# A change to a kernel

A Trainium2 kernel in Tile. Each change is traced through the code before it is run; then its result is given, and at the end why.

## The inputs

From the reference program:

~~~python
D_MODEL = 1024
BATCH = 1
SEQ = 512
DEPTH = 2
GRID_W = 64
CTX_LEN = 256
N_EVEN = (DEPTH + 1) // 2
N_ODD = DEPTH // 2
EPS = 1e-6
ML_HEADS = 4
ML_DK = 64
ML_DV = 128
ML_CHUNK = 64
SC_WIDTH = D_MODEL // 2
CONV_K = 3
HYB_SIZES = (ML_HEADS * ML_DK, ML_HEADS * ML_DK, ML_HEADS * ML_DV, ML_HEADS * ML_DV, 4 * ML_HEADS, SC_WIDTH, SC_WIDTH, SC_WIDTH)
HYB_IN = sum(HYB_SIZES)
HYB_OUT = ML_HEADS * ML_DV + SC_WIDTH
ATT_HEADS = 16
KV_HEADS = 4
HEAD_DIM = 64
ATT_IN = (ATT_HEADS + 2 * KV_HEADS) * HEAD_DIM
Q_BLOCK = 128
ROPE_THETA = 10000.0
MLP_HIDDEN = 4 * D_MODEL
MEM_LEN = 256
ROPE_THETA_2 = 500000.0
MLA_HEADS = 8
MLA_NOPE = 64
MLA_ROPE = 32
MLA_V = 64
MLA_Q_LORA = 384
MLA_KV_LORA = 256
DIFF_HEADS = 8
DIFF_D = 64
DIFF_ROT = DIFF_D // 4
MEM_HEADS = 4
MEM_HD = 128
N_BRANCH = 3
D_FF = 4 * D_MODEL
DEEPNORM_ALPHA = (2 * DEPTH) ** 0.25
DEEPNORM_BETA = (8 * DEPTH) ** -0.25
LN_EPS = 1e-5
MLA_OUT = MLA_HEADS * MLA_V
DIFF_QK = DIFF_HEADS * 2 * DIFF_D
def setup_inputs(seed=0):
    out = dict(first_inputs(seed))
    for name, value in second_inputs(seed + 1).items():
        if name != "x":
            out[name + "_2"] = value
    return out
def setup_inputs(seed=0):
    import zlib
    import numpy as np
    out = dict(_drawn_inputs(seed))
    spreads = {}
    factors = {'mlstm_norm_g': 5.931,
     'q_norm_g': 8.0,
     'k_norm_g': 8.0,
     'b_gate_2': 8.0,
     'mla_q_norm_2': 8.0,
     'mla_kv_norm_2': 8.0,
     'mla_w_uq_2': 3.527,
     'diff_lambda_2': 5.394,
     'diff_subln_2': 8.0}
    for name, (base, spread) in spreads.items():
        noise = np.random.default_rng([zlib.crc32(name.encode()), seed]).standard_normal(out[name].shape)
        drawn = base * np.exp(spread * noise) if base else spread * noise
        out[name] = __import__('jax').numpy.asarray(drawn.astype(out[name].dtype))
    for name, factor in factors.items():
        out[name] = (out[name] * factor).astype(out[name].dtype)
    return out
~~~

## The kernel

This version passes the check below. Parts that the changes do not touch are left out, as marked.

~~~python
import math
from contextlib import ExitStack
import numpy as np
import concourse.bass as bass
import concourse.tile as tile
from concourse import mybir
F32 = mybir.dt.float32
F32R = mybir.dt.float32r
I32 = mybir.dt.int32
AF = mybir.ActivationFunctionType
ALU = mybir.AluOpType
AX = mybir.AxisListType
PSUM = bass.MemoryType.PSUM
DRAM = bass.MemoryType.DRAM
P = 128
T = 512
TC = 256
TA = T + TC
KB = 8
# ... lines 20 to 30 left out
    def add(name, src, sub, rows, cols):
        kb = (rows[1] - rows[0]) // P
        t[name] = (kb, len(cols), lambda i: _tiles(sub(i[src])[rows[0]:rows[1]][:, cols]))
# ... lines 34 to 51 left out
        for kk in range(2):
            add(f"hv{half}_{kk}", h, l(0), (kk * 512, (kk + 1) * 512), cols)
    for j in range(4):
        for nm, o in (("ho", 1024), ("hgb", 1552), ("hgc", 2064), ("hu", 2576)):
# ... lines 56 to 99 left out
CHUNKS = _chunk_table()
# ... lines 101 to 108 left out
def _vec_table():
# ... lines 110 to 118 left out
        for nm in ("ln1_g", "ln1_b", "ln2_g", "ln2_b"):
# ... lines 120 to 122 left out
    def rows(i, k):
# ... lines 124 to 148 left out
        for pr in range(2):
# ... lines 150 to 185 left out
    for n, (kb, c, f) in CHUNKS.items():
# ... lines 187 to 255 left out
    def __init__(self, X, H, a, b, key, v=0):
        self.X, self.H, self.sl, self.n, self.key, self.v = X, H, slice(a, b), b - a, key, v
    def act(self):
        return self.H[0][:, :, self.sl], self.H[1][:, :, self.sl]
class Kern:
    RAW, SPL = 4, 3
    POOL_LO = 3
# ... lines 263 to 269 left out
        self.done = set()
# ... lines 271 to 274 left out
    def pool(self, es, name, bufs=1, space=None, side=None):
# ... lines 276 to 281 left out
    def t(self, pool, shape, dt=F32, tag=None, bufs=None):
        self.n += 1
        kw = {}
        if bufs is not None:
            kw["bufs"] = bufs
        return pool.tile(shape, dt, tag=tag or f"t{self.n}", name=f"{tag or 't'}_{self.n}", **kw)
    def mm(self, out, lhsT, rhs, start=True, stop=True):
        self.npe += 1
        self.last = self.nc.tensor.matmul(out, lhsT=lhsT, rhs=rhs, start=start, stop=stop, skip_group_check=True)
    def tp(self, out, in_, ident):
# ... lines 292 to 298 left out
    def cs(self, name, a=0, b=None, rows=P):
        o = CST_OFF[name]
        b = CONSTS[name].shape[1] if b is None else b
        return self.cst[:rows, o + a:o + b]
    def split(self, hi, lo, src, eng=None, add=None):
        nc = self.nc
        if add is None:
            nc.scalar.copy(out=hi, in_=src)
            (eng or nc.vector).tensor_tensor(out=lo, in0=src, in1=hi.bitcast(F32), op=ALU.subtract)
        else:
            nc.scalar.activation(out=hi, in_=src, func=AF.Identity, bias=add)
            nc.vector.scalar_tensor_tensor(out=lo, in0=src, scalar=add, in1=hi.bitcast(F32), op0=ALU.add, op1=ALU.subtract)
    def _dma(self, k):
        n = self.order[k]
        kb, c, _ = CHUNKS[n]
# ... lines 314 to 317 left out
    def _split(self, k):
        n = self.order[k]
        kb, c, _ = CHUNKS[n]
# ... lines 321 to 331 left out
        eng = self.nc.gpsimd if self.POOL_LO and self.nsplit % self.POOL_LO == 0 else self.nc.vector
# ... lines 333 to 346 left out
    def weight(self, name):
        assert self.order[self.pos] == name, (self.order[self.pos], name)
        to = self.pos + 1
        seen = 0
        while to < len(self.order) and seen < 1:
            seen += not self.order[to].startswith("ada")
            to += 1
        self.ahead(max(to, self.spos))
        w = self.spl.pop(self.pos)
        self.pos += 1
        return w
    def ada(self, name):
        nc = self.nc
        w = self.weight(name)[0]
        L, j = int(name[3]), int(name.split("_")[1])
        for v in range(2):
# ... lines 363 to 365 left out
            nc.vector.scalar_tensor_tensor(out=junk, in0=w[:, :1024], scalar=0.5, in1=self.sc[:, v, :], op0=ALU.mult, op1=ALU.mult, accum_out=self.mods[:, L, v, j:j + 1])
    def ada_end(self, L, c0, c1):
        for v in range(2):
            if v == 1 and L == 1:
                c1 = min(c1, 2)
            s = slice(8 * c0, 8 * c1)
# ... lines 372 to 376 left out
    def gemm(self, outs, w, c0, n, acts, ks, start=True, stop=True):
        hi, lo = w[0], w[1]
        for i, (kw, ka) in enumerate(ks):
            a, z = start and i == 0, stop and i == len(ks) - 1
            wh, wl = hi[:, kw, c0:c0 + n], lo[:, kw, c0:c0 + n]
            for o, (ah, al) in zip(outs, acts):
                self.mm(o, wh, ah[:, ka, :], start=a, stop=False)
            for o, (ah, al) in zip(outs, acts):
                self.mm(o, wh, al[:, ka, :], start=False, stop=False)
            for o, (ah, al) in zip(outs, acts):
                self.mm(o, wl, ah[:, ka, :], start=False, stop=z)
            yield 3 * C512 * sum(ah.shape[2] for ah, _ in acts) / 512
    def gemm_tok(self, out, ws, act, tsl, k0s, start=True, stop=True):
        ah, al = act
        nw = len(ws)
        for i, (w, k0) in enumerate(zip(ws, k0s)):
            for kw in range(w[2]):
                a = start and i == 0 and kw == 0
                z = stop and i == nw - 1 and kw == w[2] - 1
                self.mm(out, ah[:, k0 + kw, tsl], w[0][:, kw, :], start=a, stop=False)
                self.mm(out, ah[:, k0 + kw, tsl], w[1][:, kw, :], start=False, stop=False)
                self.mm(out, al[:, k0 + kw, tsl], w[0][:, kw, :], start=False, stop=z)
                yield 3 * C512 * w[3] / 512
    @staticmethod
    def run(g):
        for _ in g:
            pass
    def weave(self, A, G, ratio):
        cost = [0.0, 0.0]
        gens = [A, G]
        blocked = [None, None]
        alive = [True, True]
        while any(alive):
            if blocked[0] in self.done:
                blocked[0] = None
            if blocked[1] in self.done:
                blocked[1] = None
            want = 0 if cost[0] * ratio <= cost[1] else 1
            for who in (want, 1 - want):
                if alive[who] and blocked[who] is None:
                    break
            else:
                raise RuntimeError(f"stuck {blocked} {alive}")
            try:
                r = next(gens[who])
                if isinstance(r, tuple):
                    if r[1] not in self.done:
                        blocked[who] = r[1]
                else:
                    cost[who] += r
# ... lines 427 to 445 stand in the diff
        for j in range(tt // P):
            self.mm(ps[:, w * j:w * (j + 1)], acc[:, j * P:(j + 1) * P], ind)
    def meanvar(self, ps, n, d, eps):
        v = self.t(self.sm, [P, 32], F32, tag="var", bufs=2)[:, :n]
        self.nc.vector.tensor_scalar(out=v, in0=ps, scalar1=1.0 / d, scalar2=eps, op0=ALU.mult, op1=ALU.add)
        return v
    def bcast(self, ps, r, n):
        for j in range(n):
            self.mm(ps[:, j * P:(j + 1) * P], r[:, j:j + 1].to_broadcast([P, P]), self.cs("ident"))
    def tmp(self, wk, n, tag="tmp", bufs=4):
        return self.t(wk, [P, T], tag=tag, bufs=bufs)[:, :n]
    def rms_stats(self, s, pp, wk):
        nc = self.nc
        acc = self.tmp(wk, s.n, "acc", 2)
        for b in range(KB):
            if b == 0:
                nc.scalar.activation(out=acc, in_=s.X[:, b, s.sl], func=AF.Square)
            else:
                q = self.tmp(wk, s.n)
                nc.scalar.activation(out=q, in_=s.X[:, b, s.sl], func=AF.Square)
                nc.vector.tensor_tensor(out=acc, in0=acc, in1=q, op=ALU.add)
        st = self.t(pp, [P, 512], tag="st", bufs=2)
        self.colsum(st, acc, s.n)
        return self.rsqrt(self.meanvar(st[:, :s.n // P], s.n // P, 1024, 1e-6), s.n // P)
    def rms_apply(self, s, r, A, B, pp, wk):
        bc = self.t(pp, [P, 512], tag="st", bufs=2)
        self.bcast(bc, r, s.n // P)
        for b in range(KB):
            x = self.tmp(wk, s.n)
            self.nc.vector.scalar_tensor_tensor(out=x, in0=s.X[:, b, s.sl], scalar=A[:, b:b + 1], in1=bc[:, :s.n], op0=ALU.mult, op1=ALU.mult)
            self.split(s.H[0][:, b, s.sl], s.H[1][:, b, s.sl], x, add=B[:, b:b + 1])
    def rms_cols(self, wk, L, which):
        A = self.t(wk, [P, 2, 8], tag="A")
        c = 24 * which
        for v in range(2):
            if v == 1 and L == 1 and which:
                continue
            self.nc.vector.scalar_tensor_tensor(out=A[:, v, :], in0=self.mods[:, L, v, c + 8:c + 16], scalar=1.0, in1=self.vec(f"n{which + 1}g{L}", 0, 8), op0=ALU.add, op1=ALU.mult)
        return [(A[:, v, :], self.mods[:, L, v, c:c + 8]) for v in range(2)]
    def ln_part(self, s, g, b_, pp, wk, out=None):
# ... lines 486 to 491 left out
        st = self.t(pp, [P, 512], tag="st", bufs=2)
        self.colsum(st, acc, n)
        mu = self.meanvar(st[:, :n // P], n // P, 1024, 0.0)
        bc = self.t(pp, [P, 512], tag="st", bufs=2)
        self.bcast(bc, mu, n // P)
        acc2 = self.tmp(wk, n, "acc", 2)
        for b in range(KB):
            x = X[:, b, s.sl]
            nc.vector.tensor_tensor(out=x, in0=x, in1=bc[:, :n], op=ALU.subtract)
            q = acc2 if b == 0 else self.tmp(wk, n)
            nc.scalar.activation(out=q, in_=x, func=AF.Square)
            if b:
                nc.vector.tensor_tensor(out=acc2, in0=acc2, in1=q, op=ALU.add)
        st = self.t(pp, [P, 512], tag="st", bufs=2)
        self.colsum(st, acc2, n)
        r = self.rsqrt(self.meanvar(st[:, :n // P], n // P, 1024, 1e-5), n // P)
        bc = self.t(pp, [P, 512], tag="st", bufs=2)
        self.bcast(bc, r, n // P)
        for b in range(KB):
            x = X[:, b, s.sl]
            y = self.tmp(wk, n)
            nc.vector.scalar_tensor_tensor(out=y, in0=x, scalar=g[:, b:b + 1], in1=bc[:, :n], op0=ALU.mult, op1=ALU.mult)
            nc.vector.tensor_scalar(out=x, in0=y, scalar1=b_[:, b:b + 1], scalar2=None, op0=ALU.add)
            if out is None:
                self.split(s.H[0][:, b, s.sl], s.H[1][:, b, s.sl], x)
            elif b % 4 == 3:
                nc.sync.dma_start(out=out[:, b - 3:b + 1, s.sl], in_=X[:, b - 3:b + 1, s.sl])
    def block(self, w, c0, ks, streams, src, pp):
        outs = [self.t(pp, [P, 512], tag="p" + s.key, bufs=self.mmb[s.key])[:, :s.n] for s in streams]
        self.run(self.gemm(outs, w, c0, P, [src(s) for s in streams], ks))
        return list(zip(streams, outs))
    def proj8(self, name, ks, src, full, parts, pp, evac, after):
        for n in range(4):
            for s, o in self.block(self.weight(f"{name}{n}"), 0, ks, full, src, pp):
# ... lines 526 to 532 left out
    def mlp(self, n1, n2, L, full, parts, pp, wk, nk, evac, after, mid=None):
# ... lines 534 to 538 left out
        def up(e, j, w, streams):
            for s, o in self.block(w, 0, ks8, streams, Stream.act, pp):
                hh, hl = hid[e][s.key]
# ... lines 542 to 578 left out
        self.sm = self.pool(ctx, "small")
# ... lines 580 to 590 left out
        self.H = tuple(self.t(Hp, [P, KB, T], F32R, tag=f"H{x}") for x in "hl")
# ... lines 592 to 610 left out
    def layer0(self, es, er):
        nc = self.nc
        Hx, Hc = self.H, self.Hc
        bgp = self.bgp = self.pool(es, "bg")
        self.sc = self.t(bgp, [P, 2, 1024], tag="sc")
        with ExitStack() as e1:
# ... lines 617 to 621 left out
            C = self.t(sp, [P, KB, TC], tag="ctx")
            X = self.t(sp, [P, KB, T], tag="x")
# ... lines 624 to 641 left out
            S = (Stream(C, Hc, 0, TC, "c", 1), Stream(X, Hx, 0, T, "x", 0))
# ... lines 643 to 674 left out
        X = self.X = self.t(xc, [P, KB, T], tag="X")
        C = self.C = self.t(xc, [P, KB, TC], tag="C")
        nc.sync.dma_start(out=C, in_=self.a["ctxT"])
        nc.sync.dma_start(out=X, in_=self.a["xT"])
        S = (Stream(C, Hc, 0, TC, "c", 1), Stream(X, Hx, 0, T, "x", 0))
        nk = self.pool(es, "nrm")
        pp = self.pool(es, "ps1", bufs=2, space=PSUM)
# ... lines 682 to 703 left out
    def mixer(self, es, Hx, Hc):
        nc = self.nc
        pm = self.pool(es, "mix")
        pp = self.pool(es, "psm", bufs=2, space=PSUM)
# ... lines 708 to 714 left out
        gp = self.t(rp, [P, 6, 4, 36], tag="gp")
# ... lines 716 to 722 left out
        ident = self.cs("ident")
        ks = [(i, i) for i in range(KB)]
# ... lines 725 to 731 left out
        for nm, dst, sc in (("hq", q, 0.125), ("hk", k, 1.0)):
# ... lines 733 to 740 left out
        for half in range(2):
            ws = [self.weight(f"hv{half}_0"), self.weight(f"hv{half}_1")]
            for i, (act, sl) in enumerate(tok):
# ... lines 744 to 748 left out
                if half == 0:
                    tp = self.t(pp, [P, 512], tag="ms")
# ... lines 751 to 796 left out
    def mlstm(self, es, e_rows, rp, pm, pp, q, kz, va, ktm, gp, og):
        nc = self.nc
        ident, rev, negi = self.cs("ident"), self.cs("rev"), self.cs("negi")
        R = 36
        row = lambda tag: self.t(rp, [R, TA], tag=tag)
        A_, B_, C_, D_, E_, M_ = (row("r" + c) for c in "abcdem")
        def rows(dst, kind, bias):
# ... lines 804 to 842 left out
        qs = (A_, M_, C_, E_, B_)
# ... lines 844 to 864 left out
        st = self.t(pm, [P, 2, 5, 2, 129], tag="st")
# ... lines 866 to 882 left out
        def fin(c, hs):
            sq = self.t(pm, [P, P], tag="sqj", bufs=1)
            ss = self.t(self.sm, [P, 4], tag="ss", bufs=2)
            for h in range(4):
                nc.scalar.activation(out=sq, in_=hs[:, h, :], func=AF.Square, accum_out=ss[:, h:h + 1])
            r = self.rsqrt(self.meanvar(ss, 4, 128, 1e-6), 4)
            nc.gpsimd.tensor_tensor(out=hs, in0=hs, in1=r.rearrange("p (h o) -> p h o", o=1).to_broadcast([P, 4, P]), op=ALU.mult)
            yield 1
            ps = self.t(pp, [P, 512], tag="ms")
            for h in range(4):
                self.tp(ps[:, h * P:(h + 1) * P], hs[:, h, :], ident)
            ov = og[:, :, c * P:(c + 1) * P]
            nc.vector.tensor_tensor(out=ov, in0=ps.rearrange("p (h n) -> p h n", h=4), in1=ov, op=ALU.mult)
            yield 1
        pend = None
        for c in range(6):
            S = self.t(pp, [P, 512], tag="S", bufs=1)
# ... lines 900 to 904 left out
            for d in range(2):
# ... lines 906 to 908 left out
                mask = self.cs(("maskf", "maskb")[d]).rearrange("p (o n) -> p o n", o=1).to_broadcast([P, 4, P])
# ... lines 910 to 928 left out
                nm = self.t(pp, [P, 2, 512], tag="nm", bufs=1)
                for h in range(4):
                    pr, i = h // 2, h % 2
# ... lines 932 to 954 left out
    def softmax(self, S, out, scale, ssum):
        nc = self.nc
        nm = self.t(self.sm, [P, 2], tag="nm", bufs=4)
        nc.vector.tensor_reduce(out=nm[:, 0:1], in_=S, axis=AX.XY if len(S.shape) == 3 else AX.X, op=ALU.max, negate=True)
        b = nm[:, 0:1]
        if scale != 1.0:
            nc.vector.tensor_scalar(out=nm[:, 1:2], in0=b, scalar1=scale, scalar2=None, op0=ALU.mult)
            b = nm[:, 1:2]
        nc.scalar.activation(out=out, in_=S, func=AF.Exp, bias=b, scale=scale, accum_out=ssum)
    def transposed(self, pp, src, n, hi, lo):
        ps = self.t(pp, [P, 512], tag="t")
        for i in range(n):
            self.tp(ps[:, i * P:(i + 1) * P], src[:, i * P:(i + 1) * P], self.cs("ident"))
        self.split(hi, lo, ps[:, :n * P].rearrange("p (a b) -> p a b", a=n))
# ... lines 969 to 974 left out
    def rope(self, wk, ps, n, cos, sin, mask, dst):
        nc = self.nc
        t1 = self.t(wk, [P, T], tag="rp1", bufs=1)[:n]
        t2 = self.t(wk, [P, T], tag="rp2", bufs=1)[:n]
        nc.vector.stream_shuffle(out=t2, in_=ps, mask=mask)
        nc.vector.tensor_tensor(out=t1, in0=ps, in1=cos, op=ALU.mult)
        nc.gpsimd.tensor_tensor(out=t2, in0=t2, in1=sin, op=ALU.mult)
        nc.vector.tensor_tensor(out=dst, in0=t1, in1=t2, op=ALU.add)
    def layer1_kv(self, ea):
        nc = self.nc
        Hx, Hc = self.H, self.Hc
        kv = self.pool(ea, "kv")
        K2 = self.K2 = self.t(kv, [P, 4, TA], F32R, tag="K2")
        K3 = self.K3 = self.t(kv, [P, 4, TA], F32R, tag="K3")
        V = self.V = self.t(kv, [P, 6, 4, P], F32R, tag="V")
        tab = self.tab = self.t(kv, [P, 2, T], tag="tab")
        g8 = self.g8 = self.t(kv, [P, 1], tag="g8")
        nc.sync.dma_start(out=tab, in_=self.a["axial"])
        nc.vector.tensor_scalar(out=g8, in0=self.vec("qg"), scalar1=0.125, scalar2=None, op0=ALU.mult)
        mask = [i ^ 16 for i in range(32)]
        if True:
            with ExitStack() as e1:
                xp = self.pool(e1, "xin1")
                pp = self.pool(e1, "psk", bufs=2, space=PSUM)
                self.more(e1, 1, "ak", "av")
                self.mark("l1 kv")
                kfs = []
                ws = [self.weight(f"ak{j}") for j in range(2)]
                wv = [self.weight(f"av{j}") for j in range(2)]
                for j in range(2):
                    kfs.append((self.t(xp, [P, TA], tag="kf", bufs=2), self.t(xp, [P, TA], tag="ksq", bufs=2)))
                def kproj(j, act, d):
                    o = self.t(pp, [P, 512], tag="px")[:, :d.stop - d.start]
                    self.run(self.gemm([o], ws[j], 0, P, [act], [(k, k) for k in range(KB)]))
                    nc.scalar.copy(out=kfs[j][0][:, d], in_=o)
                    nc.scalar.activation(out=kfs[j][1][:, d], in_=o, func=AF.Square)
                def vproj(i):
                    act, sl = tok[i]
                    o = self.t(pp, [P, 512], tag="px")
                    self.run(self.gemm_tok(o[:, :256], wv, act, sl, [0, 4]))
                    o4 = o[:, :256].rearrange("p (h d) -> p h d", h=4)
                    self.split(V[:, i, :, 0:64], V[:, i, :, 64:128], o4)
                tok = [(Hc, slice(0, P)), (Hc, slice(P, 2 * P))] + [(Hx, slice(i * P, (i + 1) * P)) for i in range(4)]
                for j in range(2):
                    kproj(j, Hc, slice(0, TC))
                vproj(0)
                vproj(1)
                for j in range(2):
                    kproj(j, Hx, slice(TC, TA))
                def kprep(j):
                    kf, sq = kfs[j]
                    st = self.t(pp, [P, 512], tag="st", bufs=2)
                    self.colsum(st, sq, TA, self.cs("ind2"))
                    r = self.rsqrt(self.meanvar(st[:, :12], 12, 64, 1e-6), 12)
                    bc = [self.t(pp, [P, 512], tag="st", bufs=2), self.t(pp, [P, 512], tag="bc", bufs=1)]
                    rx = self.t(xp, [P, 12, 64], tag="rx", bufs=1)
                    nc.scalar.copy(out=rx, in_=r.rearrange("p (h o) -> p h o", o=1).to_broadcast([P, 12, 64]))
                    yield
                    for i in range(6):
                        b = bc[i >= 2]
                        i0 = i if i < 2 else i - 2
                        self.mm(b[:, i0 * P:(i0 + 1) * P], rx[:, 2 * i:2 * i + 2, :].rearrange("p h o -> p (h o)"), self.cs("ident"))
                    kg = self.vec("kg")
                    nc.vector.scalar_tensor_tensor(out=kf[:, :TC], in0=kf[:, :TC], scalar=kg, in1=bc[0][:, :TC], op0=ALU.mult, op1=ALU.mult)
                    nc.vector.scalar_tensor_tensor(out=kf[:, TC:], in0=kf[:, TC:], scalar=kg, in1=bc[1], op0=ALU.mult, op1=ALU.mult)
                    self.rope(xp, kf[:, TC:], P, tab[:, 0, :], tab[:, 1, :], mask, kf[:, TC:])
                    for i in range(2):
                        s, hd = slice(64 * i, 64 * i + 64), 2 * j + i
                        o_ = slice(64 - 64 * i, 128 - 64 * i)
                        nc.scalar.copy(out=K2[s, hd, :], in_=kf[s, :])
                        nc.scalar.copy(out=K2[o_, hd, :], in_=kf[s, :])
                        for d, e in ((s, nc.vector), (o_, nc.gpsimd)):
                            e.tensor_tensor(out=K3[d, hd, :], in0=kf[s, :], in1=K2[s, hd, :].bitcast(F32), op=ALU.subtract)
                    yield
                gens = [kprep(0), kprep(1)]
                for i in range(2, 6):
                    vproj(i)
                    next(gens[(i - 2) // 2])
    def layer1_att(self, ea):
        nc = self.nc
        Hx, K2, K3, V, tab, g8 = self.H, self.K2, self.K3, self.V, self.tab, self.g8
        mask = [i ^ 16 for i in range(32)]
        if True:
            op = self.pool(ea, "o1")
            O = (self.t(op, [P, KB, T], F32R, tag="Oh"), self.t(op, [P, KB, T], F32R, tag="Ol"))
# ... lines 1060 to 1167 stand in the diff
        X = self.X = self.t(xp, [P, KB, T], tag="X")
        nc.sync.dma_start(out=X, in_=self.xd)
        with ExitStack() as e2:
            nk = self.pool(e2, "nrm1")
            pp = self.pool(e2, "ps2", bufs=6, space=PSUM)
            self.more(e2, 3, "aout")
            AB = self.rms_cols(self.cp, 1, 1)
            full = [Stream(X, Hx, 0, T, "x")]
            parts = [Stream(X, Hx, 0, 256, "x"), Stream(X, Hx, 256, 512, "x")]
# ... lines 1177 to 1182 stand in the diff
    def layer1_mlp(self, es):
        nc = self.nc
        X, H = self.X, self.H
        with self.er1:
            pp = self.pool(es, "ps3", bufs=6, space=PSUM)
            wk = self.pool(es, "mlp1")
            self.more(es, 3, "f1_1", "f2_1")
            full = [Stream(X, H, 0, T, "x")]
            parts = [Stream(X, H, 0, 256, "x"), Stream(X, H, 256, 512, "x")]
            def after(s):
                for b in range(KB):
                    self.split(H[0][:, b, s.sl], H[1][:, b, s.sl], X[:, b, s.sl])
            self.mlp("f1", "f2", 1, full, parts, pp, wk, wk, lambda s, n, o, e: self.res1(s, n, o, 40), after, mid=self.second_tables)
            if self.stop == "l1":
                nc.sync.dma_start(out=self.a["out"], in_=X)
    def stack_q(self, q, src):
        nc = self.nc
        for i in range(2):
            s, o_ = slice(64 * i, 64 * i + 64), slice(64 - 64 * i, 128 - 64 * i)
            nc.scalar.copy(out=q[s, i, :], in_=src[s, :])
            nc.vector.tensor_tensor(out=q[o_, i, :], in0=src[s, :], in1=q[s, i, :].bitcast(F32), op=ALU.subtract)
    def second_tables(self):
        nc = self.nc
        with ExitStack() as es:
            wk = self.pool(es, "tab")
            pi = self.t(wk, [P, T], I32, tag="pi")
            pf = self.t(wk, [P, T], tag="pf")
            a = self.t(wk, [P, T], tag="a")
            kk = self.t(wk, [P, T], tag="kk")
            u = self.t(wk, [P, T], tag="u")
            o = self.t(wk, [P, 4, T], tag="o")
            nc.sync.dma_start(out=pi, in_=self.a["pos"].to_broadcast([P, T]))
# ... lines 1215 to 1217 left out
            c2 = float(np.float32(1.9340515136718750e-03))
            c3 = 2 * math.pi - c1 - c2
            ts = nc.vector.tensor_scalar
            for i in range(2):
                ts(out=a, in0=pf, scalar1=self.cs("inv", 2 * i, 2 * i + 1), scalar2=None, op0=ALU.mult)
                ts(out=kk, in0=a, scalar1=1.0 / (2 * math.pi), scalar2=None, op0=ALU.mult)
                ts(out=kk, in0=kk, scalar1=magic, scalar2=None, op0=ALU.add)
                ts(out=kk, in0=kk, scalar1=-magic, scalar2=None, op0=ALU.add)
                for c in (c1, c2, c3):
                    nc.vector.scalar_tensor_tensor(out=a, in0=kk, scalar=-c, in1=a, op0=ALU.mult, op1=ALU.add)
                for ph in range(2):
                    if ph == 1:
                        ts(out=a, in0=a, scalar1=math.pi / 2, scalar2=None, op0=ALU.add)
                    for sgn, op in ((1.0, ALU.is_gt), (-1.0, ALU.is_lt)):
                        ts(out=u, in0=a, scalar1=sgn * math.pi, scalar2=-sgn * 2 * math.pi, op0=op, op1=ALU.mult)
                        nc.vector.tensor_tensor(out=a, in0=a, in1=u, op=ALU.add)
                    ts(out=u, in0=a, scalar1=3.1415925, scalar2=-3.1415925, op0=ALU.min, op1=ALU.max)
                    nc.scalar.activation(out=o[:, 2 * i + 1 - ph, :], in_=u, func=AF.Sin)
                ts(out=o[:, 2 * i + 1, :], in0=o[:, 2 * i + 1, :], scalar1=self.cs("inv", 2 * i + 1, 2 * i + 2), scalar2=None, op0=ALU.mult)
            ts(out=o[:, 2, :], in0=o[:, 2, :], scalar1=self.cs("inv", 4, 5), scalar2=self.cs("inv", 5, 6), op0=ALU.mult, op1=ALU.add)
            nc.sync.dma_start(out=self.tabs, in_=o)
    def second(self, L):
        nc = self.nc
        H = self.H
        ks = [(k, k) for k in range(KB)]
        with ExitStack() as es:
            with ExitStack() as ep:
                pp = self.pool(ep, "pss", bufs=2, space=PSUM)
                newO = lambda p: [self.t(p, [P, 4, T], F32R, tag=f"O{x}") for x in "hl"]
                er = ep.enter_context(ExitStack())
                with ExitStack() as e1:
                    mp = self.pool(e1, "mla")
                    self.mark(f"s{L} mla proj")
                    st = self.mla_proj(L, mp, pp)
# ... lines 1252 to 1255 left out
                    G = self.gate_pre(L, 0, mg, pp)
                    with ExitStack() as e2:
                        ap = self.pool(e2, "mlaa")
                        self.mark(f"s{L} mla att")
                        self.weave(self.mla_att(L, st, ap, pp, O_mla), G, 0.5)
# ... lines 1261 to 1279 left out
            X = self.t(mgp, [P, KB, T], tag="mg")
# ... lines 1281 to 1283 left out
            with ExitStack() as ep:
# ... lines 1285 to 1291 left out
                def evac(s, n, o, e=0):
                    x = X[:, n, s.sl]
                    if e == 0:
                        nc.vector.scalar_tensor_tensor(out=x, in0=x, scalar=ALPHA, in1=o, op0=ALU.mult, op1=ALU.add)
                    else:
                        nc.vector.tensor_tensor(out=x, in0=o, in1=x, op=ALU.add)
# ... lines 1298 to 1302 left out
    def mla_proj(self, L, mp, pp):
        nc = self.nc
        H = self.H
# ... lines 1306 to 1308 left out
        K = [[self.t(mp, [P, T], F32R, tag=f"K{v}{x}") for x in "hl"] for v in range(4)]
        V = self.t(mp, [P, 4, 8, P], F32R, tag="V")
        with ExitStack() as es:
# ... lines 1312 to 1314 left out
            tab = self.t(cp, [P, 2, T], tag="tab")
# ... lines 1316 to 1321 left out
            mask = [i ^ 16 for i in range(32)]
            accs = {}
            def proj(j, w=None, sl=slice(0, T)):
                w = w or self.weight(f"c{L}_{j}")
                o = self.t(pp, [P, 512], tag="px")[:, :sl.stop - sl.start]
                self.run(self.gemm([o], w, 0, P, [tuple(h[:, :, sl] for h in H)], [(k, k) for k in range(KB)]))
                nc.scalar.copy(out=cf[:, j, sl], in_=o)
                which = j >= 3
                if j in (0, 3):
                    if sl.start == 0:
                        accs[which] = self.t(cp, [P, T], tag="acc", bufs=2)
                    nc.scalar.activation(out=accs[which][:, sl], in_=o, func=AF.Square)
                else:
                    s = self.t(cp, [P, T], tag="rp2", bufs=1)[:, sl]
                    nc.scalar.activation(out=s, in_=o, func=AF.Square)
                    nc.vector.tensor_tensor(out=accs[which][:, sl], in0=accs[which][:, sl], in1=s, op=ALU.add)
            def stat(which):
                st = self.t(pp, [P, 512], tag="t")
                self.colsum(st, accs[which], T)
                return self.rsqrt(self.meanvar(st[:, :4], 4, 256 if which else 384, 1e-6), 4)
            def apply(which, r):
                bc = self.t(pp, [P, 512], tag="t")
# ... lines 1344 to 1361 left out
            rows = {0: 64, 1: 0, 2: 96, 3: 32}
# ... lines 1363 to 1392 left out
    def mla_att(self, L, st, ap, pp, O):
        nc = self.nc
        qn, qp, kn, K, V = st
        Q = [[self.t(ap, [P, T], F32R, tag=f"Q{e}{x}") for x in "hl"] for e in range(2)]
        scale = 96 ** -0.5
        todo = {}
        add = lambda i, f: todo.setdefault(i, []).append(f)
        pt, os_, ot = {}, {}, {}
# ... lines 1401 to 1407 left out
        def tr(i, Pm):
            u = i % 4
            if u % 2 == 0:
                pt[i // 2] = [self.t(ap, [P, 4, 256], F32R, tag=f"pt{x}", bufs=2) for x in "hl"]
            us = slice((u % 2) * P, (u % 2) * P + P)
            self.transposed(pp, Pm, 4, pt[i // 2][0][:, :, us], pt[i // 2][1][:, :, us])
        def av(i):
            h, u = i // 4, i % 4
            if u == 1:
                os_[0] = self.t(pp, [P, 512], tag="o", bufs=1)
            o = os_[0][:, (u // 2) * 256:(u // 2) * 256 + 256]
            for kb in range(4):
                for x in range(2):
                    self.mm(o, V[:, kb, h, :], pt[i // 2][x][:, kb, :], start=kb == 0 and x == 0, stop=kb == 3 and x == 1)
            del pt[i // 2]
        def fin(i):
            h = i // 4
            o = os_[0]
            tp = self.t(ap, [64, T], tag="otmp", bufs=1)
            nc.scalar.copy(out=tp, in_=o[64:128, :])
            e = h % 2
            if e == 0:
                ot[0] = self.t(ap, [P, T], tag="ot", bufs=1)
            nc.vector.tensor_tensor(out=ot[0][64 * e:64 * e + 64, :], in0=o[0:64, :], in1=tp, op=ALU.add)
            if e == 1:
                self.split(O[0][:, h // 2, :], O[1][:, h // 2, :], ot[0])
        prep(0)
        n = 32
        for i in range(n + 4):
            if i < n:
                h, u = i // 4, i % 4
                v, e = h % 4, h % 2
                S = self.t(pp, [P, 512], tag="s", bufs=3)
                us = slice(u * P, (u + 1) * P)
# ... lines 1442 to 1444 left out
                Pm = self.t(ap, [P, T], tag="P", bufs=3)
                ss = self.t(self.sm, [P, 1], tag="ssum", bufs=4)
# ... lines 1447 to 1481 left out
    def branch(self, L, b, Os, mg, pp, wk, M=None):
        nc = self.nc
        for q in range(4):
            ts = []
# ... lines 1486 to 1524 left out
        scale = 128 ** -0.5
        todo = {}
        add = lambda i, f: todo.setdefault(i, []).append(f)
        pt, os_ = {}, {}
        def tr(i, Pm):
            pt[i] = [self.t(mp, [P, 2, 256], F32R, tag=f"pt{x}", bufs=2) for x in "hl"]
            ps = self.t(pp, [P, 512], tag="t")
            for kb in range(2):
                for u in range(2):
                    self.tp(ps[:, (2 * kb + u) * P:(2 * kb + u + 1) * P], Pm[:, u, kb * P:(kb + 1) * P], self.cs("ident"))
            self.split(pt[i][0].rearrange("p a b -> p (a b)"), pt[i][1].rearrange("p a b -> p (a b)"), ps)
        def av(i):
            h, pr = i // 2, i % 2
            if pr == 0:
                os_[0] = self.t(pp, [P, 512], tag="o", bufs=1)
            o = os_[0][:, pr * 256:pr * 256 + 256]
            for kb in range(2):
                vs = slice(kb * 512 + h * P, kb * 512 + (h + 1) * P)
                self.mm(o, Vm[0][:, vs], pt[i][0][:, kb, :], start=kb == 0, stop=False)
                self.mm(o, Vm[0][:, vs], pt[i][1][:, kb, :], start=False, stop=False)
                self.mm(o, Vm[1][:, vs], pt[i][0][:, kb, :], start=False, stop=kb == 1)
            if pr == 1:
                self.split(O[0][:, h, :], O[1][:, h, :], os_[0])
            del pt[i]
# ... lines 1549 to 1579 left out
        ks = [(k, k) for k in range(KB)]
        mask = [i ^ 8 if i < 16 else i for i in range(32)]
# ... lines 1582 to 1635 left out
        scale = 0.125
        todo = {}
        add = lambda i, f: todo.setdefault(i, []).append(f)
        pt, os_, on = {}, {}, {}
        def tr(i, Pm):
            u = i % 4
            if u % 2 == 0:
                pt[i // 2] = [self.t(ap, [P, 4, 256], F32R, tag=f"pt{x}", bufs=2) for x in "hl"]
            us = slice((u % 2) * P, (u % 2) * P + P)
            self.transposed(pp, Pm, 4, pt[i // 2][0][:, :, us], pt[i // 2][1][:, :, us])
# ... lines 1646 to 1664 left out
        def stat(h):
            st = self.t(pp, [P, 512], tag="t")
            self.colsum(st, on[h][1], T)
            on[h].append(self.rsqrt(self.meanvar(st[:, :4], 4, 128, 1e-5), 4))
        def fin(h):
            ot, sq, r = on.pop(h)
            bc = self.t(pp, [P, 512], tag="t")
            self.bcast(bc, r, 4)
            nc.vector.scalar_tensor_tensor(out=ot, in0=ot, scalar=sg, in1=bc, op0=ALU.mult, op1=ALU.mult)
            O = self.O_diff[h // 4]
            self.split(O[0][:, h % 4, :], O[1][:, h % 4, :], ot)
# ... lines 1676 to 1736 left out
~~~

## The check

Each version is built for the chip and then run in the instruction-level simulator with its race detector on. The run must end, and the outputs must be finite and agree with the reference within bounds. A version can fail by a data race, a semaphore race, a deadlock, NaN or inf, wrong values, a read of memory that it has not written, or a refusal by the build. The simulator fills memory that was never written with NaN and refuses most reads of bytes that still belong to an earlier tile. Tile gives a tile its slot at its first write; tiles of one tag take their slots in the order in which the code first writes them, while other ready work may be reordered; a deadlock over slots is found when the kernel is built.

## Change 1, to the kernel above

~~~diff
--- before.py
+++ after.py
@@ -427,19 +427,29 @@
             except StopIteration:
                 alive[who] = False
     def rsqrt(self, v, n, rows=P):
+        y, ops = self.rsqrt_ops(v, n, rows)
+        for f in ops:
+            f()
+        return y
+    def rsqrt_ops(self, v, n, rows=P):
         nc = self.nc
         i = self.t(self.sm, [P, 32], I32, tag="rsi", bufs=2)[:rows, :n]
         y = self.t(self.sm, [P, 32], F32, tag="rsy", bufs=4)[:rows, :n]
         h = self.t(self.sm, [P, 32], F32, tag="rsh", bufs=2)[:rows, :n]
         q = self.t(self.sm, [P, 32], F32, tag="rsq", bufs=2)[:rows, :n]
-        nc.vector.tensor_scalar(out=i, in0=v.bitcast(I32), scalar1=1, scalar2=None, op0=ALU.logical_shift_right)
-        nc.vector.tensor_scalar(out=y.bitcast(I32), in0=i, scalar1=-1.0, scalar2=float(0x5F3759DF), op0=ALU.mult, op1=ALU.add)
-        nc.vector.tensor_scalar(out=h, in0=v, scalar1=-0.5, scalar2=None, op0=ALU.mult)
+        ts = nc.vector.tensor_scalar
+        ops = [
+            lambda: ts(out=i, in0=v.bitcast(I32), scalar1=1, scalar2=None, op0=ALU.logical_shift_right),
+            lambda: ts(out=y.bitcast(I32), in0=i, scalar1=-1.0, scalar2=float(0x5F3759DF), op0=ALU.mult, op1=ALU.add),
+            lambda: ts(out=h, in0=v, scalar1=-0.5, scalar2=None, op0=ALU.mult),
+        ]
         for _ in range(3):
-            nc.vector.tensor_tensor(out=q, in0=y, in1=y, op=ALU.mult)
-            nc.vector.tensor_tensor(out=q, in0=q, in1=h, op=ALU.mult)
-            nc.vector.scalar_tensor_tensor(out=y, in0=q, scalar=1.5, in1=y, op0=ALU.add, op1=ALU.mult)
-        return y
+            ops += [
+                lambda: nc.vector.tensor_tensor(out=q, in0=y, in1=y, op=ALU.mult),
+                lambda: nc.vector.tensor_tensor(out=q, in0=q, in1=h, op=ALU.mult),
+                lambda: nc.vector.scalar_tensor_tensor(out=y, in0=q, scalar=1.5, in1=y, op0=ALU.add, op1=ALU.mult),
+            ]
+        return y, ops
     def colsum(self, ps, acc, tt, ind=None):
         ind = self.ones if ind is None else ind
         w = ind.shape[1]
@@ -1060,108 +1070,8 @@
             with ExitStack() as e2:
                 ap = self.pool(e2, "att1")
                 pp = self.pool(e2, "psa", bufs=2, space=PSUM)
-                q2 = {}
-                def qproj(b):
-                    w = self.weight(f"aq{b}")
-                    o = self.t(pp, [P, 512], tag="px", bufs=1)
-                    for c in self.gemm([o], w, 0, P, [Hx], [(k, k) for k in range(KB)]):
-                        yield c
-                    qf = self.t(ap, [P, T], tag="qf", bufs=2)
-                    sq = self.t(ap, [P, T], tag="rp1", bufs=1)
-                    nc.scalar.copy(out=qf, in_=o)
-                    nc.scalar.activation(out=sq, in_=o, func=AF.Square)
-                    q2[b] = (qf, sq)
-                def qstat(b):
-                    qf, sq = q2[b]
-                    st = self.t(pp, [P, 512], tag="px", bufs=1)
-                    self.colsum(st, sq, T, self.cs("ind2"))
-                    r = self.rsqrt(self.meanvar(st[:, :8], 8, 64, 1e-6), 8)
-                    rx = self.t(ap, [P, T], tag="rp2", bufs=1).rearrange("p (h o) -> p h o", o=64)
-                    nc.scalar.copy(out=rx, in_=r.rearrange("p (h o) -> p h o", o=1).to_broadcast([P, 8, 64]))
-                    q2[b] = (qf, rx)
-                    yield 1
-                def qfin(b):
-                    qf, r = q2[b]
-                    bc = self.t(pp, [P, 512], tag="px", bufs=1)
-                    for i in range(4):
-                        self.mm(bc[:, i * P:(i + 1) * P], r[:, 2 * i:2 * i + 2, :].rearrange("p h o -> p (h o)"), self.cs("ident"))
-                    nc.vector.scalar_tensor_tensor(out=qf, in0=qf, scalar=g8, in1=bc, op0=ALU.mult, op1=ALU.mult)
-                    self.rope(ap, qf, P, tab[:, 0, :], tab[:, 1, :], mask, qf)
-                    yield 1
-                    if b >= 2:
-                        yield ("need", f"a{b - 2}")
-                    q = self.t(ap, [P, 2, T], F32R, tag="q2", bufs=2)
-                    self.stack_q(q, qf)
-                    q2[b] = q
-                    self.done.add(f"q{b}")
-                def G():
-                    for b in range(8):
-                        yield from qproj(b)
-                        yield from qstat(b)
-                        yield from qfin(b)
-                def A():
-                    todo = {}
-                    add = lambda i, f: todo.setdefault(i, []).append(f)
-                    units = [(b, hh, u) for b in range(8) for hh in range(2) for u in range(4)]
-                    pt, ot, os_ = {}, {}, {}
-                    def tr(i, Pm):
-                        b, hh, u = units[i]
-                        pr = (i // 2)
-                        if u % 2 == 0:
-                            pt[pr] = [[self.t(ap, [P, 3, 256], F32R, tag=f"pt{x}", bufs=4) for x in "hl"] for _ in range(2)]
-                        us = slice((u % 2) * P, (u % 2) * P + P)
-                        for hf in range(2):
-                            self.transposed(pp, Pm[:, hf * 384:hf * 384 + 384], 3, pt[pr][hf][0][:, :, us], pt[pr][hf][1][:, :, us])
-                    def av(i):
-                        b, hh, u = units[i]
-                        pr = i // 2
-                        if u == 1:
-                            os_[0] = self.t(pp, [P, 512], tag="o", bufs=1)
-                        o = os_[0][:, (u // 2) * 256:(u // 2) * 256 + 256]
-                        for kb in range(6):
-                            for x in range(2):
-                                self.mm(o, V[:, kb, b // 2, :], pt[pr][kb // 3][x][:, kb % 3, :], start=kb == 0 and x == 0, stop=kb == 5 and x == 1)
-                        del pt[pr]
-                    def fin(i):
-                        b, hh, u = units[i]
-                        o = os_[0]
-                        tp = self.t(ap, [64, T], tag="otmp", bufs=1)
-                        nc.scalar.copy(out=tp, in_=o[64:128, :])
-                        if hh == 0:
-                            ot[0] = self.t(ap, [P, T], tag="ot", bufs=1)
-                        nc.vector.tensor_tensor(out=ot[0][64 * hh:64 * hh + 64, :], in0=o[0:64, :], in1=tp, op=ALU.add)
-                        if hh == 1:
-                            self.split(O[0][:, b, :], O[1][:, b, :], ot[0])
-                    n = len(units)
-                    for i in range(n + 4):
-                        if i < n:
-                            b, hh, u = units[i]
-                            if hh == 0 and u == 0:
-                                yield ("need", f"q{b}")
-                            S = self.t(pp, [P, 2, 512], tag="s")
-                            for kk in range(2):
-                                ks = slice(kk * 384, kk * 384 + 384)
-                                qs = q2[b][:, hh, u * P:(u + 1) * P]
-                                self.mm(S[:, kk, :384], qs, K2[:, b // 2, ks], start=True, stop=False)
-                                self.mm(S[:, kk, :384], qs, K3[:, b // 2, ks], start=False, stop=True)
-                            Pm = self.t(ap, [P, TA], tag="P", bufs=3)
-                            ss = self.t(self.sm, [P, 1], tag="ssum", bufs=4)
-                            self.softmax(S[:, :, :384], Pm.rearrange("p (a b) -> p a b", a=2), 1.0, ss)
-                            nc.vector.reciprocal(out=ss, in_=ss)
-                            nc.gpsimd.tensor_tensor(out=Pm, in0=Pm, in1=ss.to_broadcast(list(Pm.shape)), op=ALU.mult)
-                            add(i + 2, lambda i=i, Pm=Pm: tr(i, Pm))
-                            if u % 2 == 1:
-                                add(i + 3, lambda i=i: av(i))
-                            if u == 3:
-                                add(i + 3, lambda i=i: fin(i))
-                                if hh == 1:
-                                    self.done.add(f"a{b}")
-                            yield 0.7
-                        for f in todo.pop(i, []):
-                            f()
-                            yield 1.0
                 self.mark("l1 att")
-                self.weave(A(), G(), 0.6)
+                self.att1(ap, pp, O)
         self.O1 = O
         xp = self.er1 = ExitStack()
         xp = self.pool(self.er1, "xmid", side="right")
@@ -1177,6 +1087,168 @@
             self.mark("aout")
             self.proj8("aout", [(k, k) for k in range(KB)], lambda s: tuple(o_[:, :, s.sl] for o_ in O), full, parts, pp, lambda s, n, o: self.res1(s, n, o, 16),
                        lambda s: self.rms_apply(s, self.rms_stats(s, pp, nk), *AB[0], pp, nk))
+    def att1(self, ap, pp, O):
+        nc = self.nc
+        Hx, K2, K3, V, tab, g8 = self.H, self.K2, self.K3, self.V, self.tab, self.g8
+        mask = [i ^ 16 for i in range(32)]
+        ident = self.cs("ident")
+        N = 64
+        W, px, qf, sq, rx, t1, t2, Q = {}, {}, {}, {}, {}, {}, {}, {}
+        small = []
+        def proj(g, k):
+            if k == 0:
+                px[g] = self.t(pp, [P, 512], tag="px", bufs=1)
+            w = W[g]
+            ah, al = Hx
+            for x, (a, c) in enumerate(((w[0], ah), (w[0], al), (w[1], ah))):
+                self.mm(px[g], a[:, k, :P], c[:, k, :], start=k == 0 and x == 0, stop=k == KB - 1 and x == 2)
+        def evac(g):
+            qf[g] = self.t(ap, [P, T], tag="qf", bufs=2)
+            sq[g] = self.t(ap, [P, T], tag="rp1", bufs=1)
+            nc.scalar.copy(out=qf[g], in_=px[g])
+            nc.scalar.activation(out=sq[g], in_=px.pop(g), func=AF.Square)
+        def stat(g):
+            st = self.t(pp, [P, 512], tag="t")
+            self.colsum(st, sq.pop(g), T, self.cs("ind2"))
+            v = self.t(self.sm, [P, 32], F32, tag="var", bufs=2)[:, :8]
+            r, ops = self.rsqrt_ops(v, 8)
+            small.append(lambda: nc.vector.tensor_scalar(out=v, in0=st[:, :8], scalar1=1.0 / 64, scalar2=1e-6, op0=ALU.mult, op1=ALU.add))
+            small.extend(ops)
+            rx[g] = r
+        def spread(g):
+            r = rx[g]
+            rx[g] = self.t(ap, [P, T], tag="rp2", bufs=1)
+            nc.scalar.copy(out=rx[g].rearrange("p (h o) -> p h o", o=64), in_=r.rearrange("p (h o) -> p h o", o=1).to_broadcast([P, 8, 64]))
+        def scale(g):
+            bc = self.t(pp, [P, 512], tag="t")
+            r = rx.pop(g)
+            for i in range(4):
+                self.mm(bc[:, i * P:(i + 1) * P], r[:, i * P:(i + 1) * P], ident)
+            nc.vector.scalar_tensor_tensor(out=qf[g], in0=qf[g], scalar=g8, in1=bc, op0=ALU.mult, op1=ALU.mult)
+        def rope1(g):
+            t1[g] = self.t(ap, [P, T], tag="rp1", bufs=1)
+            t2[g] = self.t(ap, [P, T], tag="rp2", bufs=1)
+            nc.vector.stream_shuffle(out=t2[g], in_=qf[g], mask=mask)
+            nc.gpsimd.tensor_tensor(out=t2[g], in0=t2[g], in1=tab[:, 1, :], op=ALU.mult)
+        def rope2(g):
+            nc.vector.tensor_tensor(out=t1[g], in0=qf[g], in1=tab[:, 0, :], op=ALU.mult)
+        def rope3(g):
+            nc.gpsimd.tensor_tensor(out=qf[g], in0=t1.pop(g), in1=t2.pop(g), op=ALU.add)
+        def stack(g, i):
+            if i == 0:
+                Q[g] = self.t(ap, [P, 2, T], F32R, tag="q2", bufs=2)
+            q = Q[g]
+            s, o_ = slice(64 * i, 64 * i + 64), slice(64 - 64 * i, 128 - 64 * i)
+            nc.scalar.copy(out=q[s, i, :], in_=qf[g][s, :])
+            nc.vector.tensor_tensor(out=q[o_, i, :], in0=qf[g][s, :], in1=q[s, i, :].bitcast(F32), op=ALU.subtract)
+        def tick(n=1):
+            for f in small[:n]:
+                f()
+            del small[:n]
+        S, Pm, nm, ss, pt, os_, ot = {}, {}, {}, {}, {}, {}, {}
+        def scores(i):
+            b, u = i // 8, i % 4
+            S[i] = self.t(pp, [P, 2, 512], tag="s")
+            for kk in range(2):
+                ks = slice(kk * 384, kk * 384 + 384)
+                q = Q[b][:, i // 4 % 2, u * P:(u + 1) * P]
+                self.mm(S[i][:, kk, :384], q, K2[:, b // 2, ks], start=True, stop=False)
+                self.mm(S[i][:, kk, :384], q, K3[:, b // 2, ks], start=False, stop=True)
+        def rowmax(i):
+            nm[i] = self.t(self.sm, [P, 2], tag="nm", bufs=4)[:, 0:1]
+            nc.vector.tensor_reduce(out=nm[i], in_=S[i][:, :, :384], axis=AX.XY, op=ALU.max, negate=True)
+        def exp(i):
+            Pm[i] = self.t(ap, [P, TA], tag="P", bufs=3)
+            ss[i] = self.t(self.sm, [P, 1], tag="ssum", bufs=4)
+            nc.scalar.activation(out=Pm[i].rearrange("p (a b) -> p a b", a=2), in_=S.pop(i)[:, :, :384], func=AF.Exp, bias=nm.pop(i), scale=1.0, accum_out=ss[i])
+        def norm(i):
+            r = ss.pop(i)
+            nc.vector.reciprocal(out=r, in_=r)
+            nc.gpsimd.tensor_tensor(out=Pm[i], in0=Pm[i], in1=r.to_broadcast([P, TA]), op=ALU.mult)
+        def tr(i, hf):
+            if i % 2 == 0:
+                pt[i // 2, hf] = [self.t(ap, [P, 3, 256], F32R, tag=f"pt{x}", bufs=4) for x in "hl"]
+            us = slice((i % 2) * P, (i % 2) * P + P)
+            p = Pm[i] if hf == 0 else Pm.pop(i)
+            self.transposed(pp, p[:, hf * 384:hf * 384 + 384], 3, *(x[:, :, us] for x in pt[i // 2, hf]))
+        def av(p, hf):
+            b, h4 = p // 4, p // 2
+            if p % 2 == 0 and hf == 0:
+                os_[h4] = self.t(pp, [P, 512], tag="o", bufs=1)
+            o = os_[h4][:, (p % 2) * 256:(p % 2) * 256 + 256]
+            x2 = pt.pop((p, hf))
+            for kb in range(3):
+                for x in range(2):
+                    self.mm(o, V[:, 3 * hf + kb, b // 2, :], x2[x][:, kb, :], start=hf == 0 and kb == 0 and x == 0, stop=hf == 1 and kb == 2 and x == 1)
+        def fin(h4):
+            b, hh = h4 // 2, h4 % 2
+            o = os_.pop(h4)
+            tp = self.t(ap, [64, T], tag="otmp", bufs=1)
+            nc.scalar.copy(out=tp, in_=o[64:128, :])
+            if hh == 0:
+                ot[0] = self.t(ap, [P, T], tag="ot", bufs=1)
+            nc.vector.tensor_tensor(out=ot[0][64 * hh:64 * hh + 64, :], in0=o[0:64, :], in1=tp, op=ALU.add)
+        for g in range(2):
+            W[g] = self.weight(f"aq{g}")
+            for k in range(KB):
+                proj(g, k)
+            if g == 0:
+                evac(0)
+                stat(0)
+                tick(len(small))
+                spread(0)
+                scale(0)
+                rope1(0)
+                rope2(0)
+                rope3(0)
+                for i in range(2):
+                    stack(0, i)
+        W[2] = self.weight("aq2")
+        with self.tc.manual_schedule():
+            for i in range(N + 6):
+                b, u = i // 8, i % 8
+                g = b + 1
+                gq, gp = g < 8, g + 1 < 8
+                if i < N:
+                    scores(i)
+                if 0 <= i - 1 < N:
+                    norm(i - 1)
+                if i % 4 == 0 and 0 <= i // 4 - 2 < 16:
+                    fin(i // 4 - 2)
+                if i < N:
+                    rowmax(i)
+                if u == 0 and gq:
+                    evac(g)
+                tick()
+                for hf in range(2):
+                    if 0 <= i - 2 < N:
+                        tr(i - 2, hf)
+                    tick()
+                if i < N:
+                    exp(i)
+                if u == 0 and 0 <= b - 2 < 8:
+                    self.split(O[0][:, b - 2, :], O[1][:, b - 2, :], ot[0], eng=nc.gpsimd)
+                if gp:
+                    proj(g + 1, u)
+                if gq and u == 0:
+                    stat(g)
+                if gq and u == 4:
+                    tick(len(small))
+                    spread(g)
+                if 0 <= i - 4 < N:
+                    av((i - 4) // 2, i % 2)
+                if gq and u == 4:
+                    scale(g)
+                if gq and u == 5:
+                    rope1(g)
+                    rope2(g)
+                if gq and u == 6:
+                    rope3(g)
+                    stack(g, 0)
+                    stack(g, 1)
+                if u == 2 and g + 2 < 8:
+                    W[g + 2] = self.weight(f"aq{g + 2}")
+                tick()
     def res1(self, s, n, o, c):
         x = s.X[:, n, s.sl]
         self.nc.vector.scalar_tensor_tensor(out=x, in0=o, scalar=self.mods[:, 1, 0, c + n:c + n + 1], in1=x, op0=ALU.mult, op1=ALU.add)
~~~

### Trace

1. Hunks in order.
   - `rsqrt` is split into `rsqrt_ops`, which allocates tags `rsi`, `rsy`, `rsh`, `rsq` and returns 12 closures.
   - The `A()`/`G()` weave in `layer1_att` is replaced by `self.att1(ap, pp, O)`.
   - New `att1` has SBUF tags `qf`, `rp1`, `rp2`, `q2`, `P`, `ptx`, `otmp`, `ot`; small tags `var`, `nm`, `ssum`; PSUM tags `px`, `t`, `s`, `o`.
   - It has a prologue for groups 0 and 1, then a loop `for i in range(N + 6)`, i = 0..69, inside `self.tc.manual_schedule()`.
   - `manual_schedule` is not printed, so its exact rules are open. Data flow below is read from the order of the calls.

2. `rsqrt_ops`: do the closures see the right variables? They capture `v`, `i`, `y`, `h`, `q`, `ts`, `nc`, none rebound after capture, and the loop variable `_` is unused. The sequence is shift, multiply-add, halve, then three times three. `rsqrt` runs all of them at once, so the other callers get the old instructions.

3. PSUM banks: `s` is [P,2,512] F32 = 4 KiB per partition = 2 banks, with 2 buffers = 4. `t` has 2 buffers = 2, `px` 1, `o` 1. The total is 8 banks of 2 KiB, exactly the eight the Trainium skill gives. The removed code used the same tags and counts.

4. Deferred statistics: does `spread(g)` read `r` before it is finished?
   - `stat(g)` at u = 0 queues 1 + 12 = 13 closures.
   - The tick ending u = 0 leaves 12. Iterations u = 1, 2, 3 make four ticks each (one after `evac`, two in the `tr` loop, one at the end), leaving 8, 4, 0.
   - At u = 4 `tick(len(small))` closes any remainder before `spread(g)`.
   - The first closure reads `st` at the tick ending u = 0, before the next `t` tile is written in iteration u = 1.

5. Single-buffer scratch.
   - `rp1`: `sq[g]` is last read by `colsum` in `stat(g)`. `t1[g]` is first written in `rope2` at u = 5 and read in `rope3` at u = 6. The next `evac` comes at u = 0.
   - `rp2`: `rx[g]` is written by `spread`, read by the four matmuls in `scale`, then `t2[g]` is written at u = 5 and read at u = 6.
   - `px`: `evac(g)` precedes `proj(g + 1, 0)` in the u = 0 iteration.
   - No new tile waits on a reader that is issued later.

6. Group pipeline: `stack(g, 0)` at i = 8b + 6 first writes `Q[b + 1]` in a two-slot tag. The tile displaced is `Q[b - 1]`, last read by `scores(8b - 1)`. `Q[1]` is complete at i = 6 and first read at i = 8. `Q[7]` is written at i = 54 and read from 56. `W[2]` is taken before the loop and read at i = 0..7; `W[3]` is taken at i = 2 and read from 8; `W[7]` is taken at i = 34 and read at 40..47. The bodies of `_split` and `ahead` are partly left out; the visible lifetimes do not conflict.

7. Attention pipeline, first trips.
   - i = 0: `scores(0)`, `rowmax(0)`, `exp(0)`. i = 1: `norm(0)`. i = 2: `tr(0, 0)` and `tr(0, 1)`. i = 3: `tr(1, ·)`.
   - `av((i - 4) // 2, i % 2)` gives av(0,0), av(0,1), av(1,0), av(1,1) at i = 4..7.
   - `P[i]` displaces `P[i - 3]`, whose transposes are emitted in iteration i - 1. `S[i]` displaces `S[i - 2]`, already read by `exp(i - 2)`.
   - Tag `o`: `fin(0)` at i = 8 comes before `av(2, 0)` later in that iteration, so the single bank is freed first.
   - The accumulation groups: av(0,·) ends before av(1,·) starts in the other half of the bank. Clearing has_written bits does not clear data, as the Trainium skill states for PSUM, so the first half survives.

8. Output side: which tile does `self.split(O[0][:, b - 2, :], O[1][:, b - 2, :], ot[0], eng=nc.gpsimd)` read?
   - `fin(h4)` runs at i = 4·(h4 + 2): fin(0) at 8, fin(1) at 12, fin(2) at 16, fin(3) at 20.
   - fin(0) sets `ot[0]` to a new tile (call it T0) and writes partitions 0..63. fin(1) has hh = 1 and writes T0 partitions 64..127. T0 holds head block 0 complete at i = 12.
   - The split for block 0 needs u = 0 and b - 2 = 0, so i = 16.
   - In iteration 16 the line `fin(i // 4 - 2)` stands above the split and runs fin(2), with hh = 0: `ot[0] = self.t(ap, [P, T], tag="ot", bufs=1)`. The name now means T1, of which `ot[0][64 * hh:64 * hh + 64, :]` writes only partitions 0..63.
   - The split then reads all 128 partitions of T1. Partitions 64..127 of T1 are first written by fin(3) at i = 20.

9. Does anything else write T1's upper half before i = 16's split, or reorder the two? Only `fin` writes `ot`. The split is traced before fin(3), so it carries no dependence on that later write. With `bufs=1`, T1 sits in T0's slot, and its upper 64 partitions still hold T0's bytes. T0 itself has no reader, so nothing after its own writes, by fin(0) and fin(1), delays its release; there is no cycle, and T1 gets the slot. The read is thus of bytes that belong to an earlier tile, in `nc.scalar.copy(out=hi, in_=src)` and again in the GpSimd subtract. This follows from call order alone.

10. A middle trip and the last. At i = 40, b = 5, fin(8) replaces `ot[0]` before the split for block 3: the same shift. At i = 64, b = 8, fin(14) replaces it before the split for block 6. Block 7 would need b = 9, i = 72, but the loop ends at 69. `O[...][:, 7, :]` is never written, while `proj8("aout", ...)` reads `o_[:, :, s.sl]` for all eight blocks. That is a second read of unwritten memory, met later.

11. Remaining operand legality. `rope3` and the split's subtract on GpSimd touch SBUF only, so the ban on PSUM for GpSimd is respected. `rowmax` and `exp` read PSUM from VectorE and ScalarE. `evac` reads `px` with two ScalarE instructions. In `stack`, the copy and the subtract keep the partitions of the removed `stack_q` call. None of these produces an earlier fault.

12. Weighing. The fault certain on every schedule is at i = 16: a full-height read of an `ot` tile with half its partitions written, in a slot whose other half is left from the previous tile. The missing block 7 comes after it. Had stale reads been allowed, the values would also be one block out. The forecast is a failure on a read of memory holding another tile's data.

Verdict before the run: it reads memory that it has not written, or goes out of bounds (chance of passing: 3 in 100).

### Result

The version read memory that it had not written, or went out of bounds.

~~~text
RuntimeError: Attempt to read data for sbuf tensor ot_1597_9827 (id: 1167) accessed memory that's potentially conflicting with
  - ot_1511_9485 (line 287, 
~~~

## Trying a fix

Steps 8 and 9 found it: `ot_1597_9827` is the new tile read half-written, `ot_1511_9485` its predecessor in the slot. Line 287 belongs to the predecessor's entry; the message is cut there. The split must follow the odd `fin` and precede the next even one, for all eight blocks.

~~~diff
--- before.py
+++ after.py
@@ -1227,6 +1227,6 @@
                 if i < N:
                     exp(i)
-                if u == 0 and 0 <= b - 2 < 8:
-                    self.split(O[0][:, b - 2, :], O[1][:, b - 2, :], ot[0], eng=nc.gpsimd)
+                if u == 4 and 0 <= b - 1 < 8:
+                    self.split(O[0][:, b - 1, :], O[1][:, b - 1, :], ot[0], eng=nc.gpsimd)
                 if gp:
                     proj(g + 1, u)
~~~

Block k is now split at i = 8k + 12, after `fin(2k + 1)` in the same iteration and four iterations before `fin(2k + 2)` renames `ot[0]`. Block 7 falls at i = 68, inside the loop's last trip of 69, so the block that step 10 found missing is written too. No tile is added. The remaining risk is a second fault hidden behind the first, in the unprinted `manual_schedule` or weight prefetch; the printed lifetimes show none. Chance of passing: 87 in 100.

The patched version passed the check.

The pass confirms that splitting block k at i = 8k + 12 closes the read and writes all eight blocks; it was not run on a chip, and how `manual_schedule` orders the calls stays unprinted. The patch cures the fault: each split reads a whole tile. It gives up no part of the change, and GpSimd keeps the subtract. Another place to mend is `fin` itself, splitting when `hh == 1`.

## Why change 1 failed

The rule is Tile's, together with Python's naming: a call of `self.t` makes a new tile, and a read through `ot[0]` gets whichever tile the name holds when the call is traced. A slot passed on carries none of its old contents legitimately. In the first kernel `fin` itself split under `if hh == 1`, so the read stood directly after the write that completed the tile, and the next rebinding could come only in a later call.

A chip would be harmed (not run): by the code, partitions 0..63 of `O` block 0 would hold block 1's values, and block 7 would never be written.

The trace in hindsight. The forecast was right, by the real cause; steps 8 and 9 decided it.

Step 12 is partly false: "the values would also be one block out". Only partitions 0..63 would be; 64..127 of the shared slot still hold block 0's own fin(1) values, and the same holds for each later block up to 6.

The second fault in step 10 is real by the count of the loop's trips, though the failing run stopped before it could show. The patched version lacks it, since b = 8, u = 4 gives i = 68, where fin(15) also runs.

The result bears out the slot reuse of step 9. Steps 6 and 7 rested on call order under the unprinted `manual_schedule` and a partly unseen `_split`; the patched version's pass leaves them standing in the simulator.

To carry over. When a consumer is moved out of the function that completes a tile into a hand-scheduled loop, work out the iteration where the tile is whole and the one where its name is rebound, and place the read between them, or keep the tile under a name of its own in a tag with a slot to spare; check also that the last tile's read falls inside the loop.
